# A change to a kernel

A Trainium2 kernel in raw Bass for eight cores. Each change is traced through the code before it is run; then its result is given, and at the end why.

## The inputs

From the reference program:

~~~python
D_MODEL = 2048
BATCH = 4
SEQ = 2048
DEPTH = 1
MEM_LEN = 256
HEAD_DIM = 128
NSA_HEADS = 8
NSA_KV_HEADS = 2
NSA_GROUP = NSA_HEADS // NSA_KV_HEADS
NSA_WIDTH = NSA_HEADS * HEAD_DIM
KV_WIDTH = NSA_KV_HEADS * HEAD_DIM
N_BRANCH = 3
CONV_WIDTH = D_MODEL - NSA_WIDTH
CONV_KERNEL = 31
CMP_LEN = 32
CMP_STRIDE = 16
SEL_BLK = 64
N_SEL = 16
WINDOW = 512
Q_BLOCK = 128
SEL_Q_CHUNK = 64
MEM_HEADS = 4
MEM_WIDTH = MEM_HEADS * HEAD_DIM
FFN_HIDDEN = -(-8 * D_MODEL // (3 * 256)) * 256
IN_SIZES = (NSA_WIDTH, KV_WIDTH, KV_WIDTH, KV_WIDTH, KV_WIDTH, KV_WIDTH, KV_WIDTH, N_BRANCH * NSA_HEADS, 2 * CONV_WIDTH)
IN_WIDTH = sum(IN_SIZES)
NEG_INF = -1e30
FORCE_BONUS = 1e3
kernel_name = 'hymba_nsa_conformer_hybrid_block'
def setup_inputs(seed: int = 0) -> dict:
    key = jax.random.key(seed)
    ks = jax.random.split(key, 40)
    f32 = jnp.float32
    def nrm(k, shape, scale):
        return jax.random.normal(k, shape, f32) * scale
    def gain(k, n):
        return 1.0 + 0.01 * jax.random.normal(k, (DEPTH, n), f32)
    L, dh = DEPTH, HEAD_DIM
    return {
        'x': nrm(ks[0], (BATCH, SEQ, D_MODEL), 1.0),
        'mem': nrm(ks[1], (BATCH, MEM_LEN, D_MODEL), 1.0),
        'norm_mix': gain(ks[2], D_MODEL),
        'w_in': nrm(ks[3], (L, D_MODEL, IN_WIDTH), D_MODEL ** -0.5),
        'gate_b': nrm(ks[4], (L, N_BRANCH * NSA_HEADS), 0.01),
        'q_norm': gain(ks[5], dh),
        'k_norm_cmp': gain(ks[6], dh),
        'k_norm_slc': gain(ks[7], dh),
        'k_norm_win': gain(ks[8], dh),
        'cmp_pos_k': nrm(ks[9], (L, CMP_LEN, dh), 0.1),
        'cmp_pos_v': nrm(ks[10], (L, CMP_LEN, dh), 0.1),
        'cmp_k_w1': nrm(ks[11], (L, CMP_LEN * dh, dh), (CMP_LEN * dh) ** -0.5),
        'cmp_k_w2': nrm(ks[12], (L, dh, dh), dh ** -0.5),
        'cmp_v_w1': nrm(ks[13], (L, CMP_LEN * dh, dh), (CMP_LEN * dh) ** -0.5),
        'cmp_v_w2': nrm(ks[14], (L, dh, dh), dh ** -0.5),
        'conv_w': nrm(ks[15], (L, CONV_KERNEL, CONV_WIDTH), CONV_KERNEL ** -0.5),
        'conv_b': nrm(ks[16], (L, CONV_WIDTH), 0.01),
        'conv_ln_g': gain(ks[17], CONV_WIDTH),
        'conv_ln_b': nrm(ks[18], (L, CONV_WIDTH), 0.01),
        'w_out': nrm(ks[19], (L, NSA_WIDTH + CONV_WIDTH, D_MODEL), (NSA_WIDTH + CONV_WIDTH) ** -0.5),
        'norm_mem_q': gain(ks[20], D_MODEL),
        'norm_mem_kv': gain(ks[21], D_MODEL),
        'w_mq': nrm(ks[22], (L, D_MODEL, MEM_WIDTH), D_MODEL ** -0.5),
        'w_mk': nrm(ks[23], (L, D_MODEL, MEM_WIDTH), D_MODEL ** -0.5),
        'w_mv': nrm(ks[24], (L, D_MODEL, MEM_WIDTH), D_MODEL ** -0.5),
        'mq_norm': gain(ks[25], dh),
        'mk_norm': gain(ks[26], dh),
        'w_mo': nrm(ks[27], (L, MEM_WIDTH, D_MODEL), MEM_WIDTH ** -0.5),
        'norm_ffn': gain(ks[28], D_MODEL),
        'w_gate': nrm(ks[29], (L, D_MODEL, FFN_HIDDEN), D_MODEL ** -0.5),
        'w_up': nrm(ks[30], (L, D_MODEL, FFN_HIDDEN), D_MODEL ** -0.5),
        'w_down': nrm(ks[31], (L, FFN_HIDDEN, D_MODEL), FFN_HIDDEN ** -0.5),
    }
~~~

## The kernel

This version passes the check below. Parts that the changes do not touch are left out, as marked.

~~~python
import numpy as np
import ml_dtypes
from contextlib import ExitStack
import concourse.bass as bass
import concourse.mybir as mybir
from concourse.bass_utils import run_bass_kernel_spmd
F32 = mybir.dt.float32
BF16 = mybir.dt.bfloat16
AF = mybir.ActivationFunctionType
ALU = mybir.AluOpType
NPBF = ml_dtypes.bfloat16
D = 2048
TQ = 1024
TC = 2048
NH = 8
# ... lines 16 to 22 left out
PV_NMIX, PV_NMQ, PV_NMKV, PV_NFFN = 0, 16, 32, 48
PV_QN, PV_KNC, PV_KNS, PV_KNW, PV_MQN, PV_MKN = 64, 65, 66, 67, 68, 69
PV_CB, PV_LNG, PV_LNB = 70, 78, 86
# ... lines 26 to 29 left out
NPV = PV_AB + 128
# ... lines 31 to 34 left out
NPH = 4
# ... lines 36 to 53 left out
WBLOCKS = _wblocks()
# ... lines 55 to 65 left out
def _add(d, tok):
    cur = d.get(tok.sem.id)
# ... lines 68 to 78 left out
class Eng:
# ... lines 80 to 91 left out
    def wait(self, tok):
# ... lines 93 to 96 left out
        if self.seen.get(tok.sem.id, 0) >= tok.val:
# ... lines 98 to 108 left out
class Scope:
# ... lines 110 to 112 left out
    def close(self):
        for off, n in self.blocks:
            self.K.arena_release(off, n)
        self.blocks = []
class Rot:
    def __init__(self, items):
        self.items = list(items)
        self.i = 0
    def next(self):
        it = self.items[self.i % len(self.items)]
        self.i += 1
        return it
class Kern:
# ... lines 126 to 130 left out
    def new_sem(self, name):
        self.nsem += 1
        return Sem(self.nc.alloc_semaphore(name=f"s{self.nsem}_{name}"))
    def buf(self, name):
        return Buf(name, self.fence)
    def free(self, bufs):
        for b in bufs:
            for t in b.w.values():
                _add(self.fence, t)
            for t in b.r.values():
                _add(self.fence, t)
# ... lines 142 to 156 left out
    def scope(self):
        return Scope(self)
    def tile(self, S, name, shape, dt, hi=False):
        esz = 4 if dt == F32 else 2
        nel = int(np.prod(shape[1:]))
        nb = (nel * esz + 63) // 64 * 64
        order = list(enumerate(self.afree))
        for i, (o, l) in (order[::-1] if hi else order):
            if l >= nb:
                if hi:
                    self.afree[i] = (o, l - nb)
                    o = o + l - nb
                else:
                    self.afree[i] = (o + nb, l - nb)
                if l == nb:
                    self.afree.pop(i)
                break
        else:
            raise RuntimeError(f"arena OOM allocating {name} {shape} ({nb}B); free={self.afree}")
        S.blocks.append((o, nb))
        self.apeak = max(self.apeak, o + nb)
        v = self.arena[:, o // 2:o // 2 + nel * esz // 2]
        if dt == F32:
            v = v.bitcast(F32)
        if len(shape) == 3:
            v = v.rearrange("p (a b) -> p a b", a=shape[1])
        elif len(shape) == 4:
            v = v.rearrange("p (a b c) -> p a b c", a=shape[1], b=shape[2])
        elif len(shape) == 5:
            v = v.rearrange("p (a b c d) -> p a b c d", a=shape[1], b=shape[2], c=shape[3])
        return v
    def _waits(self, E, r, w, pw):
# ... lines 189 to 215 left out
    def op(self, E, fn, r=(), w=(), pw=()):
        self._waits(E, r, w, pw)
        ins = fn()
        tok = E.issue(ins)
        self._upd(tok, r, w, pw)
        return tok
    def dma(self, Q, out, in_, r=(), w=(), pw=(), owner=None, **kw):
        self._waits(Q, r, w, pw)
        if owner is None:
            owner = (list(w) + list(pw) + list(r))[0]
        if owner.dsem is None:
            owner.dsem = self.new_sem("d" + owner.name)
        ins = Q.eng.dma_start(out=out, in_=in_, **kw)
        owner.dcnt += 16
        ins.then_inc(owner.dsem.h, 16)
        tok = Tok(owner.dsem, owner.dcnt, None)
        self._upd(tok, r, w, pw)
        return tok
    def mark(self, name):
        self.marks.append((name, self.PE.nins, self.ACT.nins, self.DVE.nins))
    def build(self):
# ... lines 237 to 246 left out
        self.xo = dr("xo", [D, TQ])
# ... lines 248 to 253 left out
        self.PE = Eng(self, nc.tensor, "pe", is_pe=True)
        self.ACT = Eng(self, nc.scalar, "act")
        self.DVE = Eng(self, nc.vector, "dve")
        self.POOL = Eng(self, nc.gpsimd, "pool")
        self.SP = Eng(self, nc.sync, "sp")
        PE, ACT, DVE, POOL, SP = self.PE, self.ACT, self.DVE, self.POOL, self.SP
        op, dma = self.op, self.dma
        self.arena_init()
        psum = es.enter_context(nc.psum_tensor("psum", [128, 4096], F32))
        self.bank = []
        self.bankb = []
# ... lines 265 to 268 left out
        bank, bankb = self.bank, self.bankb
        G = self.scope()
        pvec = self.tile(G, "pvec", [128, NPV], F32)
        pvb = self.buf("pvec")
        cid = self.tile(G, "cid", [128, 256], BF16)
        cidb = self.buf("cid")
        eps = self.tile(G, "eps", [128, 8], F32)
        epsb = self.buf("eps")
        dma(SP, pvec[:, :], self.pvec_d, w=[pvb])
        dma(SP, cid[:, :], self.cbf_d[:, CB_ID:CB_ID + 256], w=[cidb])
        op(DVE, lambda: nc.vector.memset(eps[:, 0:1], 1e-6), w=[epsb])
        op(DVE, lambda: nc.vector.memset(eps[:, 1:2], 1e-5), pw=[epsb])
        op(DVE, lambda: nc.vector.tensor_scalar(out=eps[:, 2:3], in0=pvec[:, PV_QN:PV_QN + 1], scalar1=DH ** -0.5, scalar2=None, op0=ALU.mult), r=[pvb], pw=[epsb])
        op(DVE, lambda: nc.vector.tensor_scalar(out=eps[:, 3:4], in0=pvec[:, PV_MQN:PV_MQN + 1], scalar1=DH ** -0.5, scalar2=None, op0=ALU.mult), r=[pvb], pw=[epsb])
        ident = cid[:, 0:128]
        ones = cid[:, 128:256]
        epsm = self.tile(G, "epsm", [128, 128], BF16)
        epsmb = self.buf("epsm")
        op(DVE, lambda: nc.vector.memset(epsm[:, :], 1e-6), w=[epsmb])
        op(DVE, lambda: nc.vector.memset(eps[:, 4:5], 1e-12), pw=[epsb])
        NSLOT = 6
        wslot = [self.tile(G, f"wslot{i}", [128, 4096], BF16) for i in range(NSLOT)]
        wslotb = [self.buf(f"wslot{i}") for i in range(NSLOT)]
# ... lines 292 to 304 stand in the diff
        self.wheld = []
        def wget():
            i = self.wcur
            self.wcur += 1
# ... lines 309 to 325 stand in the diff
        wg = self.tile(G, "wg", [128, 16, 24], BF16)
        wgb = self.buf("wg")
        w2 = self.tile(G, "w2", [128, 2, 128], BF16)
        w2b = self.buf("w2")
        kmnT = self.tile(G, "kmnT", [128, 4, 256], BF16)
        kmnTb = [self.buf(f"kmnT{h}") for h in range(4)]
        vm = self.tile(G, "vm", [128, 2, 512], BF16)
        vmb = self.buf("vm")
        rot_proj = Rot([0, 1, 2, 3])
        rot_ssq = Rot([4, 5])
        rot_tr = Rot([6, 7])
        self.flip = 0
        def evac_engine():
            self.flip ^= 1
            return ACT if self.flip else DVE
        def copy_op(E, out, in_, r, w=(), pw=()):
            if E is ACT:
                return op(ACT, lambda: nc.scalar.copy(out=out, in_=in_), r=r, w=w, pw=pw)
            return op(E, lambda: E.eng.tensor_copy(out=out, in_=in_), r=r, w=w, pw=pw)
        def sq_bufs(S, n):
            return [self.tile(S, f"sqx{j}", [128, 4, n], BF16) for j in range(2)], [self.buf(f"sqx{j}") for j in range(2)]
        def fm_sumsq(sqs, src, srcbufs, n, si, halves=1):
            sqx, sqxb = sqs
            def sq(k4):
                j = k4 % 2
                dst = sqx[j][:, :, 0:n]
                if halves > 1:
                    dst = dst.rearrange("p k (h t) -> p h k t", h=halves)
# ... lines 354 to 363 left out
        sqt = [self.tile(G, f"sqt{j}", [128, 512], BF16) for j in range(2)]
        sqtb = [self.buf(f"sqt{j}") for j in range(2)]
# ... lines 366 to 368 left out
        def pnorm(psi, n, gain_ap, gain_bufs, dst, dstb, extra=None):
# ... lines 370 to 401 left out
        A = self.scope()
        KnT = self.tile(A, "KnT", [128, 4, TC], BF16)
        KnTb = [[self.buf(f"KnT{i}_{c}") for c in range(4)] for i in range(4)]
        Vaug = self.tile(A, "Vaug", [128, 16, 4, NV], BF16)
        Vaugb = [self.buf(f"Vaug{i}") for i in range(16)]
# ... lines 407 to 470 left out
        n1.pop(0)()
        sched = {0: n1}
        n2, n3 = xnorm_steps(2), xnorm_steps(3)
        for i_, st in enumerate(n2):
            sched.setdefault(6 + i_, []).append(st)
# ... lines 476 to 480 left out
        for pair in ((0, 1), (2, 3)):
            for k_, (c0, kind) in enumerate(kvblocks):
                if pair[0] == 0:
                    kvw.append(wget())
                for c in pair:
                    kv_block(c, kind, k_, both=(k_ == 0))
                    for st in sched.get(sec, []):
                        st()
                    sec += 1
                if pair[0] == 2:
# ... lines 491 to 497 stand in the diff
        cbf = self.tile(A, "cbf", [128, CB_ID], BF16)
        cbb = self.buf("cbf")
        dma(SP, cbf[:, :], self.cbf_d[:, 0:CB_ID], w=[cbb])
        op(DVE, lambda: nc.vector.tensor_copy(out=Vaug[:, 0:2, :, 128:129].rearrange("p a b o -> p (a b) o"), in_=cbf[:, CB_REAL:CB_REAL + 1].unsqueeze(1).broadcast_to([128, 8, 1])), r=[cbb], w=Vaugb[0:2])
        MH = self.scope()
        hmT = self.tile(MH, "hmT", [128, 16, 256], BF16)
        hmTb = [self.buf(f"hmT{k}") for k in range(16)]
        rm = self.tile(MH, "rm", [128, 256], F32)
        rmb = self.buf("rm")
        sqm = sq_bufs(MH, 256)
        dma(POOL, hmT[:, :, :], self.memk.rearrange("p (k t) -> p k t", k=16), w=hmTb, owner=hmTb[0])
        own = lambda tc: (lambda kc: H[:, 1, 2 * tc:2 * tc + 2, kc, :])
        ownb = lambda tc: (lambda kc: [hTb[2 * tc][kc], hTb[2 * tc + 1][kc]])
        self.mark("q_proj")
        msi = rot_tr.next()
        msteps = fm_sumsq(sqm, lambda k4: hmT[:, k4 * 4:(k4 + 1) * 4, :], lambda k4: hmTb[k4 * 4:(k4 + 1) * 4], 256, msi)
        def mfin():
            fm_rstd(msi, 256, rm, rmb)
            for k in range(16):
                op(DVE, lambda: nc.vector.scalar_tensor_tensor(out=hmT[:, k, :], in0=hmT[:, k, :], scalar=pvec[:, PV_NMKV + k:PV_NMKV + k + 1], in1=rm[:, :], op0=ALU.mult, op1=ALU.mult), r=[rmb, pvb], w=[hmTb[k]])
# ... lines 518 to 567 left out
        kcmpb = self.buf("kcmpT")
        vcaug = self.tile(A, "vcaug", [128, 2, NVC], BF16)
        vcaugb = self.buf("vcaug")
# ... lines 571 to 582 left out
        def compress_steps(kind):
            st = {}
            def mm(g):
# ... lines 586 to 595 left out
                src = kcvcT[:, kind * 2 + g, :, :]
# ... lines 597 to 611 left out
        for j4 in range(4):
# ... lines 613 to 618 left out
            for cc in range(2):
                ch = j4 * 2 + cc
                for seg in range(3):
# ... lines 622 to 636 left out
                    op(DVE, lambda: nc.vector.tensor_tensor(out=hv, in0=ph(bank[pa][:, 0:n]), in1=sgv, op=ALU.mult), r=[bankb[pa], rttb[j]], pw=[hglub[ch]])
            for i_ in iab:
                wrel_i(i_)
        flush(0)
        P1.close()
        self.free([b for l in hTb for b in l] + [htailb, gtmpb])
        CK.close()
        self.free(kcvcb + [posbfb, posbb] + h1b)
        self.mark("attn")
        XS = self.scope()
        X = self.tile(XS, "X", [128, 8, 4, 288], BF16, hi=True)
        Xb = self.buf("X")
        for f in range(NPH):
            for s_ in range(4):
                dma(SP, X[f * 32:(f + 1) * 32, :, s_, :], hglu[s_ * 32:(s_ + 1) * 32, :, f, :, :].rearrange("p c s u -> p c (s u)"), r=hglub, pw=[Xb], owner=Xb)
        AT = self.scope()
        M = self.tile(AT, "selM", [128, 16, 512], BF16)
        Mb = self.buf("selM")
        bonus = self.tile(AT, "bonus", [128, 4, 32], F32)
# ... lines 656 to 667 stand in the diff
        oc0b = [self.buf(f"oc0_{j}") for j in range(2)]
        ocb = [self.tile(AT, f"ocb{j}", [128, 4, 128], BF16) for j in range(2)]
        ocbb = [self.buf(f"ocb{j}") for j in range(2)]
        rot_ocb = Rot([0, 1])
        rot_tmp = Rot([0, 1])
        imp = self.tile(AT, "imp", [128, 4, 32], F32)
        impb = self.buf("imp")
        sc2 = self.tile(AT, "sc2", [128, 4, 32], F32)
        sc2b = self.buf("sc2")
        m8 = self.tile(AT, "m8", [128, 16], F32)
        m8b = self.buf("m8")
        selbf = self.tile(AT, "selbf", [128, 4, 32], BF16)
        selbfb = self.buf("selbf")
        selT = self.tile(AT, "selT", [128, 512], BF16)
        selTb = self.buf("selT")
        scrb = [self.buf(f"scr{g}") for g in range(2)]
        rdt = [self.tile(AT, f"rd{j}", [128, 8], F32) for j in range(4)]
        rdb = [self.buf(f"rd{j}") for j in range(4)]
        rot_rd = Rot([0, 1, 2, 3])
# ... lines 687 to 708 left out
        def finish(b0, nv, h, tc, br, oc, ocbuf, mode, dst=None, dstb=None):
# ... lines 710 to 714 left out
            if br == 0:
                op(DVE, lambda: nc.vector.tensor_scalar(out=rv, in0=O[:, :, :, 128], scalar1=1e-30, scalar2=None, op0=ALU.max), r=ob, w=[rdb[rj]])
                op(DVE, lambda: nc.vector.reciprocal(out=rd[:, 0:4], in_=rd[:, 0:4]), w=[rdb[rj]])
            else:
                op(DVE, lambda: nc.vector.reciprocal(out=rv, in_=O[:, :, :, 128]), r=ob, w=[rdb[rj]])
            op(DVE, lambda: nc.vector.tensor_tensor(out=rd[:, 4:8], in0=rd[:, 0:4], in1=gates[:, tc * 4:tc * 4 + 4, h * 3 + br], op=ALU.mult), r=[gatesb], w=[rdb[rj]])
            f = rd[:, 4:8].rearrange("p (b j) -> p b j", b=2).unsqueeze(3).broadcast_to([128, 2, 2, 128])
            if mode == "first":
                op(DVE, lambda: nc.vector.tensor_tensor(out=oc[:, :, :].rearrange("p (b j) n -> p b j n", b=2), in0=O[:, :, :, 0:128], in1=f, op=ALU.mult), r=ob + [rdb[rj]], w=[ocbuf])
            else:
                tj = rot_tmp.next()
                op(DVE, lambda: nc.vector.tensor_tensor(out=rtt[tj][:, :].rearrange("p (b j n) -> p b j n", b=2, j=2), in0=O[:, :, :, 0:128], in1=f, op=ALU.mult), r=ob + [rdb[rj]], w=[rttb[tj]])
                ocf = oc[:, :, :].rearrange("p j n -> p (j n)")
                if mode == "add":
                    op(DVE, lambda: nc.vector.tensor_tensor(out=ocf, in0=ocf, in1=rtt[tj][:, :], op=ALU.add), r=[rttb[tj]], w=[ocbuf])
                else:
                    op(DVE, lambda: nc.vector.tensor_tensor(out=dst[:, :, :].rearrange("p j n -> p (j n)"), in0=ocf, in1=rtt[tj][:, :], op=ALU.add), r=[rttb[tj], ocbuf], w=[dstb])
# ... lines 732 to 747 stand in the diff
                    if jobs[done][3] and done == n - L:
                        break
                    jobs[done][1](pjs[done])
                    done += 1
                for it in list(later):
                    it[0] -= 1
                    if it[0] <= 0:
                        later.remove(it)
                        it[1]()
            assert done == len(jobs)
            while later:
                later.pop(0)[1]()
        jobs = []
        def cmp_job(g, h, tc, oc, ocbuf, post=None):
            nv = NVC if tc == 1 else NV
            st = {}
            def sc():
                st["b0"] = rot_O.next()
                si = rot_S.next()
                op(PE, lambda: nc.tensor.matmul(bank[si][:, :], lhsT=kcmpT[:, g, :], rhs=qnT[:, h, tc * 512:(tc + 1) * 512], start=True, stop=False), r=[kcmpb, qnTb[h][tc]], w=[bankb[si]])
# ... lines 768 to 772 left out
            def pvf(pj):
# ... lines 774 to 776 left out
                if tc == 1:
# ... lines 778 to 780 left out
                    src = acc_view(b0, nv)[:, :, :, 129:161]
# ... lines 782 to 790 left out
        def branch_jobs(g, h, tc, br, oc, ocbuf):
# ... lines 792 to 797 left out
            for n_, dl in enumerate(dls):
# ... lines 799 to 813 left out
                def mask(pj, dl=dl, j0=j0):
                    pvw = Pt[pj][:, j0 * 128:512]
                    if win:
                        if dl == 4:
                            op(DVE, lambda: nc.vector.tensor_tensor(out=pvw, in0=pvw, in1=WIN[:, j0 * 128:512], op=ALU.mult), r=[cbb], w=[Ptb[pj]])
                    elif tc == 0 or dl == 0:
                        pass
                    else:
                        md = mdiag(dl, j0)
                        if md is not None:
                            p4 = pvw.rearrange("p (b j n) -> p b j n", j=2, n=128) if j0 == 0 else pvw.rearrange("p (j n) -> p j n", n=128)
                            op(DVE, lambda: nc.vector.tensor_tensor(out=p4, in0=p4, in1=md, op=ALU.mult), r=[Mb], w=[Ptb[pj]])
                        else:
                            for j in range(j0, 4):
                                pw_ = Pt[pj][:, j * 128:(j + 1) * 128]
                                op(DVE, lambda: nc.vector.tensor_tensor(out=pw_, in0=pw_, in1=M[:, qts[j] - dl, j * 128:(j + 1) * 128], op=ALU.mult), r=[Mb], w=[Ptb[pj]])
                def pvf(pj, dl=dl, j0=j0, n_=n_, last=last):
                    b0 = st["b0"]
                    vs = (2 if win else 0) + g
                    pv(pj, j0, b0, lambda j: Vaug[:, qts[j] - dl, vs, :], lambda j: [Vaugb[qts[j] - dl]], NV, n_ == 0, last)
                    if last:
                        if win:
                            finish(b0, NV, h, tc, 2, oc, ocbuf, "add")
                        else:
# ... lines 838 to 844 stand in the diff
                                copy_op(evac_engine(), catA[:, h, tc * 512:(tc + 1) * 512].rearrange("p (f n) -> p f n", f=NPH), tv[:, 0:512].rearrange("p (n f) -> p f n", f=NPH), r=[bankb[tb2]], w=[catTb[h][tc]])
                            later.append([9, outT])
                jobs.append((sc, pvf, mask, n_ == 0))
        def topk(g):
            op(DVE, lambda: nc.vector.tensor_tensor(out=imp[:, :, :], in0=imp[:, :, :], in1=bonus[:, :, :], op=ALU.add), r=[bonusb], w=[impb])
            def one(j):
                op(DVE, lambda: nc.vector.max(out=m8[:, 0:8], in_=imp[:, j, :]), r=[impb], w=[m8b])
                op(DVE, lambda: nc.vector.match_replace(out=sc2[:, j, :], in_to_replace=m8[:, 0:8], in_values=imp[:, j, :], imm_value=-3.0e38), r=[impb, m8b], w=[sc2b])
                op(DVE, lambda: nc.vector.max(out=m8[:, 8:16], in_=sc2[:, j, :]), r=[sc2b], w=[m8b])
                op(DVE, lambda: nc.vector.tensor_scalar(out=selbf[:, j, :], in0=imp[:, j, :], scalar1=m8[:, 15:16], scalar2=None, op0=ALU.is_ge), r=[impb, m8b], w=[selbfb])
# ... lines 855 to 861 stand in the diff
                copy_op(DVE, selT[0:32, :], tbv[0:32, 0:512], r=[bankb[tb]], w=[selTb])
                dma(SP, self.selscr[g], selT[0:32, :], r=[selTb], w=[scrb[g]])
                for b_ in range(2):
                    row = self.selscr[g][b_:b_ + 1, :]
                    src = bass.AP(tensor=row.tensor, offset=row.offset, ap=[[0, 64], [1024, 16], [1, 512]])
                    dma(SP, M[b_ * 64:(b_ + 1) * 64, :, :], src, r=[scrb[g]], w=[Mb] if b_ == 0 else [], pw=[] if b_ == 0 else [Mb], owner=Mb)
            later.append([11, mbuild])
        for g in range(2):
            c1 = lambda hl: cmp_job(g, 4 * g + hl, 1, oc1[hl], oc1b[hl], post=(lambda g=g: topk(g)) if hl == 3 else None)
            c1(0)
            for hl in range(4):
                h = 4 * g + hl
                o_, ob_ = oc0[hl % 2], oc0b[hl % 2]
                cmp_job(g, h, 0, o_, ob_)
                branch_jobs(g, h, 0, 2, o_, ob_)
                c1(1 if hl == 0 else 3) if hl < 2 else None
                branch_jobs(g, h, 0, 1, o_, ob_)
                c1(2) if hl == 0 else None
            for hl in range(4):
                branch_jobs(g, 4 * g + hl, 1, 2, oc1[hl], oc1b[hl])
            for hl in range(4):
# ... lines 883 to 903 stand in the diff
        stat_bank = {(0, 0): 4, (0, 1): 5, (1, 0): 6, (1, 1): 7}
        mean = [self.tile(CV, f"mean{t}", [128, 512], F32) for t in range(2)]
        meanb = [self.buf(f"mean{t}") for t in range(2)]
        rstd = [self.tile(CV, f"rstd{t}", [128, 512], F32) for t in range(2)]
        rstdb = [self.buf(f"rstd{t}") for t in range(2)]
        t1 = [self.tile(CV, f"t1_{j}", [128, 512], F32) for j in range(2)]
        t1b = [self.buf(f"t1_{j}") for j in range(2)]
        def ln_prep(tc):
            sb0, sb1 = stat_bank[(tc, 0)], stat_bank[(tc, 1)]
            mn, rs, mb, rb_ = mean[tc], rstd[tc], meanb[tc], rstdb[tc]
            op(DVE, lambda: nc.vector.tensor_scalar(out=mn[:, :], in0=bank[sb0][:, :], scalar1=1.0 / 1024, scalar2=None, op0=ALU.mult), r=[bankb[sb0]], w=[mb])
            op(DVE, lambda: nc.vector.tensor_tensor(out=rs[:, :], in0=mn[:, :], in1=mn[:, :], op=ALU.mult), r=[mb], w=[rb_])
            op(DVE, lambda: nc.vector.scalar_tensor_tensor(out=rs[:, :], in0=bank[sb1][:, :], scalar=1.0 / 1024, in1=rs[:, :], op0=ALU.mult, op1=ALU.subtract), r=[bankb[sb1]], w=[rb_])
            op(ACT, lambda: nc.scalar.activation(out=rs[:, :], in_=rs[:, :], func=AF.Ln, bias=eps[:, 1:2]), r=[epsb], w=[rb_])
# ... lines 918 to 930 stand in the diff
            def mm():
                for kind in range(2):
# ... lines 933 to 979 stand in the diff
            return acc
# ... lines 981 to 1002 stand in the diff
        xsq = [self.tile(M, f"xsq{j}", [128, 512], BF16) for j in range(3)]
        xsqb = [self.buf(f"xsq{j}") for j in range(3)]
        rot_xsq = Rot([0, 1, 2])
        rot_o2 = Rot([0, 1, 2, 3, 4, 5])
        pend = []
        for j in range(4):
            wB, wBb = wget()
            iB = self.wheld[-1]
            for tc in range(2):
# ... lines 1012 to 1031 stand in the diff
        msx = [self.tile(M2, f"msx{t}", [128, 512], BF16) for t in range(2)]
        msxb = [self.buf(f"msx{t}") for t in range(2)]
        for tc in range(2):
            op(ACT, lambda: nc.scalar.activation(out=msx[tc][:, :], in_=bank[ms_bank[tc]][:, :], func=AF.Copy, scale=1.0 / D), r=[bankb[ms_bank[tc]]], w=[msxb[tc]])
        qmnT = self.tile(M2, "qmnT", [128, 4, TQ], BF16)
        qmnTb = [[self.buf(f"qmnT{h}_{t}") for t in range(2)] for h in range(4)]
        omT = self.tile(M2, "omT", [128, 4, TQ], BF16)
        omTb = [[self.buf(f"omT{h}_{t}") for t in range(2)] for h in range(4)]
        Pm = [self.tile(M2, f"Pm{j}", [128, 2, 512], BF16) for j in range(2)]
        Pmb = [[self.buf(f"Pm{j}_{m}") for m in range(2)] for j in range(2)]
        rlm = [self.tile(M2, f"rlm{j}", [128, 512], F32) for j in range(2)]
        rlmb = [self.buf(f"rlm{j}") for j in range(2)]
        h3T, h3Tb = h2T, h2Tb
        wmq = [wget(), wget()]
        wmo = [wget(), wget()]
        rot_pj = Rot([0, 1])
        rot_sc = Rot([2, 3])
        rot_mi = Rot([0, 1])
        def mq(h, tc):
            wt, wb = wmq[h // 2]
            psi = rot_pj.next()
            for kc in range(16):
                op(PE, lambda: nc.tensor.matmul(bank[psi][:, :], lhsT=wt[:, kc, (h % 2) * 128:(h % 2 + 1) * 128], rhs=h2T[tc][kc // 4][:, kc % 4, :], start=(kc == 0), stop=(kc == 15)), r=[wb, h2Tb[tc][kc]], w=[bankb[psi]])
            pnorm(psi, 512, eps[:, 3:4], [epsb], qmnT[:, h, tc * 512:(tc + 1) * 512], qmnTb[h][tc], extra=(msx[tc][:, :], msxb[tc]))
        def ma_s(h, tc):
            j = rot_mi.next()
            for mt in range(2):
                si = rot_sc.next()
                op(PE, lambda: nc.tensor.matmul(bank[si][:, :], lhsT=kmnT[:, h, mt * 128:(mt + 1) * 128], rhs=qmnT[:, h, tc * 512:(tc + 1) * 512], start=True, stop=True), r=[kmnTb[h], qmnTb[h][tc]], w=[bankb[si]])
                op(ACT, lambda: nc.scalar.activation(out=Pm[j][:, mt, :], in_=bank[si][:, :], func=AF.Exp), r=[bankb[si]], w=[Pmb[j][mt]])
            return j
        def ma_o(h, tc, j):
            ob, lb = 6, 7
            for mt in range(2):
                op(PE, lambda: nc.tensor.matmul(bank[lb][:, :], lhsT=ones, rhs=Pm[j][:, mt, :], start=(mt == 0), stop=(mt == 1)), r=[Pmb[j][mt], cidb], w=[bankb[lb]])
            for mt in range(2):
                op(PE, lambda: nc.tensor.matmul(bank[ob][:, :], lhsT=vm[:, mt, h * 128:(h + 1) * 128], rhs=Pm[j][:, mt, :], start=(mt == 0), stop=(mt == 1)), r=[Pmb[j][mt], vmb], w=[bankb[ob]])
            op(ACT, lambda: nc.scalar.activation(out=rlm[j][:, :], in_=bank[lb][:, :], func=AF.Ln), r=[bankb[lb]], w=[rlmb[j]])
            op(ACT, lambda: nc.scalar.activation(out=rlm[j][:, :], in_=rlm[j][:, :], func=AF.Exp, scale=-1.0), w=[rlmb[j]])
            op(DVE, lambda: nc.vector.tensor_tensor(out=omT[:, h, tc * 512:(tc + 1) * 512], in0=bank[ob][:, :], in1=rlm[j][:, :], op=ALU.mult), r=[bankb[ob], rlmb[j]], w=[omTb[h][tc]])
        rot_mo = Rot([0, 1, 2, 3])
        r3 = [self.tile(M3, f"r3_{t}", [128, 512], F32) for t in range(2)]
# ... lines 1074 to 1080 stand in the diff
            st_ = {}
            for n in range(6):
                if n < 4:
                    mq(n, tc)
                if n >= 2:
                    ma_o(n - 2, tc, st_[n - 2])
                flush(0)
                if 1 <= n <= 4:
                    st_[n - 1] = ma_s(n - 1, tc)
                for _ in range(4):
                    if h3:
                        h3.pop(0)()
            if tc == 1:
                wrel(2)
            pend = []
            for d in range(16):
                psi = rot_mo.next()
# ... lines 1098 to 1122 left out
        for jb in range(22):
# ... lines 1124 to 1126 left out
            for tc in range(2):
                for cc in range(2):
# ... lines 1129 to 1134 left out
                    if jb == 0 and tc == 0:
                        for _ in range(8):
                            h3.pop(0)()
                    sj = rot_sgt.next()
                    op(ACT, lambda: nc.scalar.activation(out=sgt[sj][:, :], in_=bank[pg][:, :], func=AF.Silu), r=[bankb[pg]], w=[sgtb[sj]])
                    op(DVE, lambda: nc.vector.tensor_tensor(out=actT[aj][:, cc, tc * 512:(tc + 1) * 512], in0=bank[pu][:, :], in1=sgt[sj][:, :], op=ALU.mult), r=[bankb[pu], sgtb[sj]], w=[actTb[aj][cc][tc]])
            wrel(2, newest=True)
            wdt, wdb = wget()
            dheld.append((aj, wdt, wdb))
            if jb % 2 == 0:
                continue
            for d in range(16):
                for tc in range(2):
                    psi = rot_mo.next()
                    n_ = 0
                    for (a_, wd_, wdb_) in dheld:
                        for cc in range(2):
                            op(PE, lambda: nc.tensor.matmul(bank[psi][:, :], lhsT=wd_[:, cc, d * 128:(d + 1) * 128], rhs=actT[a_][:, cc, tc * 512:(tc + 1) * 512], start=(n_ == 0), stop=(n_ == 3)), r=[wdb_, actTb[a_][cc][tc]], w=[bankb[psi]])
                            n_ += 1
# ... lines 1154 to 1160 stand in the diff
        self.mark("out")
        for sem, val in self.outtoks:
            SP.eng.wait_ge(sem.h, val)
        return nc
def _bf(a):
    return np.ascontiguousarray(a.astype(np.float32)).astype(NPBF)
def _own_pos():
    n = np.arange(TQ)
    return 512 * (n // 256) + 256 + n % 256
def _consts(s):
    first_real = 0 if s == 1 else 256
    slopes = 2.0 ** (-(np.arange(NH) + 1.0))
# ... lines 1173 to 1231 left out
def _conv_taps(I):
    cw = np.asarray(I["conv_w"], np.float32)[0].reshape(31, 8, 4, 32)
# ... lines 1234 to 1300 left out
~~~

## The check

Each version is built for the chip and then run in the instruction-level simulator with its race detector on. The run must end, and the outputs must be finite and agree with the reference within bounds. A version can fail by a data race, a semaphore race, a deadlock, NaN or inf, wrong values, a read of memory that it has not written, or a refusal by the build. The simulator fills memory that was never written with NaN and refuses most reads of bytes that still belong to an earlier tile.

## Change 1, to the kernel above

~~~diff
--- before.py
+++ after.py
@@ -292,13 +292,20 @@
         self.wq = []
         self.wnext_issue = 0
         self.wreleased = set()
+        self.wfree = list(range(NSLOT))
+        self.wslot_of = {}
+        self.lent = (4, 5)
+        conv0 = [b[0][0] for b in WBLOCKS].index("conv")
         def wissue(upto=10 ** 9):
             while self.wnext_issue < min(upto, len(self.wq)):
                 i = self.wnext_issue
-                if i >= NSLOT and (i - NSLOT) not in self.wreleased:
+                ok = [s for s in self.wfree if i < conv0 or s not in self.lent]
+                if not ok:
                     break
                 n_ = self.wq[i][0] * self.wq[i][1]
-                s_ = i % NSLOT
+                s_ = ok[0]
+                self.wfree.remove(s_)
+                self.wslot_of[i] = s_
                 dma(POOL, wslot[s_][:, 0:n_], self.wall[i, :, 0:n_], w=[wslotb[s_]])
                 self.wnext_issue += 1
         self.wcur = 0
@@ -309,17 +316,20 @@
             wissue()
             assert i < self.wnext_issue, "weight block not issuable: too many blocks held"
             self.wheld.append(i)
-            s_ = i % NSLOT
+            s_ = self.wslot_of[i]
             shp = self.wq[i]
             return wslot[s_][:, 0:shp[0] * shp[1]].rearrange("p (k n) -> p k n", k=shp[0]), wslotb[s_]
         def wrel_i(i):
             self.wheld.remove(i)
             self.wreleased.add(i)
+            self.wfree.append(self.wslot_of[i])
             wissue()
         def wrel(n=None, newest=False):
             n = len(self.wheld) if n is None else n
             for _ in range(n):
-                self.wreleased.add(self.wheld.pop(-1 if newest else 0))
+                i = self.wheld.pop(-1 if newest else 0)
+                self.wreleased.add(i)
+                self.wfree.append(self.wslot_of[i])
             wissue()
         kvblocks = [(C_KC, "kc"), (C_VC, "vc"), (C_KSL, "ksl"), (C_KW, "kw"), (C_VSL, "vsl"), (C_VW, "vw")]
         self.wq = [shp for _, shp in WBLOCKS]
@@ -491,7 +501,8 @@
                     wrel(1)
         S0.close()
         self.free(sq0[1] + rxb + [b for l in hTb for b in l])
-        qnT = self.tile(A, "qnT", [128, NH, TQ], BF16)
+        CT = self.scope()
+        qnT = self.tile(CT, "qnT", [128, NH, TQ], BF16)
         qnTb = [[self.buf(f"qnT{h}_{c}") for c in range(2)] for h in range(NH)]
         gates = self.tile(A, "gates", [128, 8, 24], F32)
         gatesb = self.buf("gates")
@@ -656,12 +667,11 @@
         bonusb = self.buf("bonus")
         dma(SP, bonus[:, :, :], self.bonus_d.rearrange("p (i n) -> p i n", i=4), w=[bonusb])
         NP_ = 8
-        Pt = [self.tile(AT, f"Pt{j}", [128, 512], BF16) for j in range(NP_)]
-        Ptb = [self.buf(f"Pt{j}") for j in range(NP_)]
+        Pt = [self.tile(AT, f"Pt{j}", [128, 512], BF16) for j in range(NP_ - 2)] + sqt
+        Ptb = [self.buf(f"Pt{j}") for j in range(NP_ - 2)] + sqtb
         rot_P = Rot(range(NP_))
         rot_S = Rot([0, 1, 6])
         rot_O = Rot([2, 4])
-        rot_T = Rot([7])
         oc1 = [self.tile(AT, f"oc1_{j}", [128, 4, 128], F32) for j in range(4)]
         oc1b = [self.buf(f"oc1_{j}") for j in range(4)]
         oc0 = [self.tile(AT, f"oc0_{j}", [128, 4, 128], F32) for j in range(2)]
@@ -732,16 +742,72 @@
             return rj
         HG.close()
         self.free(hglub)
-        CT = self.scope()
-        catA = self.tile(CT, "catA", [128, 8, TQ], BF16, hi=True)
-        catTb = [[self.buf(f"catT{c}_{t}") for t in range(2)] for c in range(16)]
+        catA = qnT
+        catTb = qnTb + [[self.buf(f"catT{c}_{t}") for t in range(2)] for c in range(8)]
+        assert all(i in self.wfree for i in self.lent)
+        self.free([wslotb[i] for i in self.lent])
+        CV = self.scope()
+        cvp_ = [wslot[i][:, :].bitcast(F32).rearrange("p (c t) -> p c t", c=2) for i in self.lent]
+        cvp_ += [self.tile(CV, f"cv{j}", [128, 2, TQ], F32) for j in range(2)]
+        cvx = lambda ch, tc: cvp_[ch // 2][:, ch % 2, tc * 512:(tc + 1) * 512]
+        cvb_ = [[self.buf(f"cv{c}_{t}") for t in range(2)] for c in range(8)]
+        stg = [self.tile(AT, f"stg{j}", [128, 512], F32) for j in range(2)]
+        stgb = [self.buf(f"stg{j}") for j in range(2)]
+        xres = [[None, None] for _ in range(16)]
+        xrb = [[None, None] for _ in range(16)]
+        xorder = [(4 * j + dd, tc) for j in range(4) for tc in range(2) for dd in range(4)]
+        def xres_load(d, tc):
+            xres[d][tc] = self.tile(G, f"xres{d}_{tc}", [128, 512], F32, hi=True)
+            xrb[d][tc] = self.buf(f"xres{d}_{tc}")
+            dma(SP, xres[d][tc], self.xo[d * 128:(d + 1) * 128, tc * 512:(tc + 1) * 512], w=[xrb[d][tc]])
+        cst = {}
+        def conv_mm(n, m0, m1):
+            cp, s_ = n // 4, n % 4
+            for q in range(m0, m1):
+                b2, m = q // 9, q % 9
+                bi = 2 * n + b2
+                if bi % 3 == 0 and m == 0:
+                    if cst:
+                        wrel_i(cst["i"])
+                    cst["w"] = wget()
+                    cst["i"] = self.wheld[-1]
+                cw, cwb = cst["w"]
+                Xv = X[:, 2 * cp + b2, s_, :].rearrange("p (s u) -> p s u", s=4)
+                op(PE, lambda: nc.tensor.matmul(bank[7][:, b2 * 256:(b2 + 1) * 256], lhsT=cw[:, bi % 3, m * 128:(m + 1) * 128], rhs=Xv[:, :, m:m + 64], start=(m == 0 and b2 == 0), stop=(m == 8), skip_group_check=True), r=[cwb, Xb], w=[bankb[7]])
+        def conv_evac(n):
+            cp, s_ = n // 4, n % 4
+            j = n % 2
+            copy_op(evac_engine(), stg[j][:, :], bank[7][:, :], r=[bankb[7]], w=[stgb[j]])
+            for f in range(NPH):
+                dst = cvp_[cp][s_ * 32:(s_ + 1) * 32, :, :].rearrange("p c (t f n) -> p c t f n", t=2, f=NPH)[:, :, :, f, :]
+                src = stg[j][f * 32:(f + 1) * 32, :].rearrange("p (c t n) -> p c t n", c=2, t=2)
+                dma(SP, dst, src, r=[stgb[j]], pw=[b for c in range(2) for b in cvb_[2 * cp + c]], owner=cvb_[2 * cp][0])
+        def conv_end():
+            wrel_i(cst["i"])
+            XS.close()
+            self.free([Xb])
+            for d, tc in xorder[0:9]:
+                xres_load(d, tc)
+        fill = []
+        for n in range(16):
+            for q in range(0, 18, 3):
+                fill.append(lambda n=n, q=q: conv_mm(n, q, q + 3))
+            fill.append(lambda n=n: conv_evac(n))
+            fill.append(lambda: None)
+        fill.append(conv_end)
         later = []
         def run_jobs(jobs, L=5, D=3):
             pjs = []
             done = 0
+            F0, F1 = 36, len(jobs) - 16
+            nf = len(fill)
+            emitted = 0
             for n in range(len(jobs) + L + 2):
                 if n < len(jobs):
                     pjs.append(jobs[n][0]())
+                while fill and n >= F0 and emitted < nf * (n - F0 + 1) / (F1 - F0):
+                    fill.pop(0)()
+                    emitted += 1
                 if 0 <= n - D < len(jobs) and jobs[n - D][2] is not None:
                     jobs[n - D][2](pjs[n - D])
                 while done < len(jobs) and done <= n - L:
@@ -838,7 +904,7 @@
                             cj = rot_ocb.next()
                             finish(b0, NV, h, tc, 1, oc, ocbuf, "last", ocb[cj], ocbb[cj])
                             def outT():
-                                tb2 = rot_T.next()
+                                tb2 = rot_S.next()
                                 tv = bank[tb2].bitcast(BF16)
                                 for j in range(4):
                                     op(PE, lambda: nc.tensor.transpose(out=tv[:, j * 128:(j + 1) * 128], in_=ocb[cj][:, j, :], identity=ident), r=[ocbb[cj], cidb], w=[bankb[tb2]])
@@ -855,7 +921,7 @@
             for j in range(4):
                 later.append([1 + 2 * j, lambda j=j: one(j)])
             def mbuild():
-                tb = rot_T.next()
+                tb = rot_S.next()
                 tbv = bank[tb].bitcast(BF16)
                 for j in range(4):
                     op(PE, lambda: nc.tensor.transpose(out=tbv[0:32, j * 128:(j + 1) * 128], in_=selbf[:, j, :], identity=ident), r=[selbfb, cidb], w=[bankb[tb]])
@@ -883,21 +949,13 @@
                 branch_jobs(g, 4 * g + hl, 1, 1, oc1[hl], oc1b[hl])
         run_jobs(jobs)
         AT.close()
-        self.free([bonusb, impb, sc2b, m8b, selbfb, selTb, Mb] + Ptb + oc1b + oc0b + ocbb + rdb)
+        self.free([bonusb, impb, sc2b, m8b, selbfb, selTb, Mb] + Ptb[0:NP_ - 2] + oc1b + oc0b + ocbb + rdb + stgb)
         A.close()
-        self.free([b for l in KnTb for b in l] + Vaugb + [b for l in qnTb for b in l] + [gatesb, kcmpb, vcaugb, cbb])
-        self.mark("conv")
-        CV = self.scope()
-        xres = [None, None]
-        xrb = [[None, None] for _ in range(16)]
-        def xres_load(tc):
-            xres[tc] = self.tile(G, f"xres{tc}", [128, 16, 512], F32, hi=(tc == 0))
-            for d in range(16):
-                xrb[d][tc] = self.buf(f"xres{d}_{tc}")
-                dma(SP, xres[tc][:, d, :], self.xo[d * 128:(d + 1) * 128, tc * 512:(tc + 1) * 512], w=[xrb[d][tc]])
-        xres_load(0)
-        cv = self.tile(CV, "cv", [128, 8, TQ], F32)
-        cvb_ = [[self.buf(f"cv{c}_{t}") for t in range(2)] for c in range(8)]
+        self.free([b for l in KnTb for b in l] + Vaugb + [gatesb, kcmpb, vcaugb, cbb])
+        self.mark("w_out")
+        for d, tc in xorder[9:]:
+            xres_load(d, tc)
+        catB = self.tile(CT, "catB", [128, 8, TQ], BF16)
         cvs = [self.tile(CV, f"cvs{j}", [128, 2, 512], BF16) for j in range(2)]
         cvsb = [self.buf(f"cvs{j}") for j in range(2)]
         rot_cvs = Rot([0, 1])
@@ -918,13 +976,12 @@
             op(ACT, lambda: nc.scalar.activation(out=rs[:, :], in_=rs[:, :], func=AF.Exp, scale=-0.5), w=[rb_])
         def ln_chunk(tc, ch):
             j = ch % 2
-            op(DVE, lambda: nc.vector.scalar_tensor_tensor(out=t1[j][:, :], in0=cv[:, ch, tc * 512:(tc + 1) * 512], scalar=pvec[:, PV_CB + ch:PV_CB + ch + 1], in1=mean[tc][:, :], op0=ALU.add, op1=ALU.subtract), r=[cvb_[ch][tc], meanb[tc], pvb], w=[t1b[j]])
+            op(DVE, lambda: nc.vector.scalar_tensor_tensor(out=t1[j][:, :], in0=cvx(ch, tc), scalar=pvec[:, PV_CB + ch:PV_CB + ch + 1], in1=mean[tc][:, :], op0=ALU.add, op1=ALU.subtract), r=[cvb_[ch][tc], meanb[tc], pvb], w=[t1b[j]])
             op(DVE, lambda: nc.vector.tensor_tensor(out=t1[j][:, :], in0=t1[j][:, :], in1=rstd[tc][:, :], op=ALU.mult), r=[rstdb[tc]], w=[t1b[j]])
             op(ACT, lambda: nc.scalar.activation(out=catB[:, ch, tc * 512:(tc + 1) * 512], in_=t1[j][:, :], func=AF.Silu, scale=pvec[:, PV_LNG + ch:PV_LNG + ch + 1], bias=pvec[:, PV_LNB + ch:PV_LNB + ch + 1]), r=[t1b[j], pvb], w=[catTb[8 + ch][tc]])
-        cvp = []
         def cv_stats(ch, tc):
             sj = rot_cvs.next()
-            src = cv[:, ch, tc * 512:(tc + 1) * 512]
+            src = cvx(ch, tc)
             cb1 = pvec[:, PV_CB + ch:PV_CB + ch + 1]
             op(DVE, lambda: nc.vector.tensor_scalar(out=cvs[sj][:, 0, :], in0=src, scalar1=cb1, scalar2=None, op0=ALU.add), r=[cvb_[ch][tc], pvb], w=[cvsb[sj]])
             op(ACT, lambda: nc.scalar.activation(out=cvs[sj][:, 1, :], in_=src, func=AF.Square, bias=cb1), r=[cvb_[ch][tc], pvb], pw=[cvsb[sj]])
@@ -933,47 +990,13 @@
                     sb_ = stat_bank[(tc, kind)]
                     op(PE, lambda: nc.tensor.matmul(bank[sb_][:, :], lhsT=ones, rhs=cvs[sj][:, kind, :], start=(ch == 0), stop=(ch == 7)), r=[cvsb[sj], cidb], w=[bankb[sb_]])
             return mm
-        pend = []
-        cw = None
-        for n in range(16):
-            cp, s_ = n // 4, n % 4
-            psi = rot_proj.next()
-            for b2 in range(2):
-                bi = 2 * n + b2
-                if bi % 3 == 0:
-                    if cw is not None:
-                        wrel(1)
-                    cw, cwb = wget()
-                Xv = X[:, 2 * cp + b2, s_, :].rearrange("p (s u) -> p s u", s=4)
-                for m in range(9):
-                    op(PE, lambda: nc.tensor.matmul(bank[psi][:, b2 * 256:(b2 + 1) * 256], lhsT=cw[:, bi % 3, m * 128:(m + 1) * 128], rhs=Xv[:, :, m:m + 64], start=(m == 0 and b2 == 0), stop=(m == 8), skip_group_check=True), r=[cwb, Xb], w=[bankb[psi]])
-            while len(pend) > 0:
-                pend.pop(0)()
-            if cvp:
-                pend.append(cv_stats(*cvp.pop(0)))
-            for f in range(NPH):
-                dstv = cv[s_ * 32:(s_ + 1) * 32, 2 * cp:2 * cp + 2, :].rearrange("p c (t f n) -> p c t f n", t=2, f=NPH)[:, :, :, f, :]
-                srcv = bank[psi][f * 32:(f + 1) * 32, :].rearrange("p (c t n) -> p c t n", c=2, t=2)
-                copy_op(ACT if n % 2 else DVE, dstv, srcv, r=[bankb[psi]], pw=cvb_[2 * cp] + cvb_[2 * cp + 1])
-            if s_ == 3:
-                cvp += [(2 * cp + c, t) for c in range(2) for t in range(2)]
-        while cvp or pend:
-            while pend:
-                pend.pop(0)()
-            if cvp:
-                pend.append(cv_stats(*cvp.pop(0)))
-        wrel(1)
-        XS.close()
-        self.free([Xb])
-        catB = self.tile(CT, "catB", [128, 8, TQ], BF16)
-        self.mark("w_out")
         ms_bank = [6, 7]
         def add_res(psi, d, tc):
-            dst = xres[tc][:, d, :]
+            dst = xres[d][tc][:, :]
             op(DVE, lambda: nc.vector.tensor_tensor(out=dst, in0=bank[psi][:, :], in1=dst, op=ALU.add), r=[bankb[psi]], w=[xrb[d][tc]])
         def sq_res(d, tc):
             j = rot_xsq.next()
-            src = xres[tc][:, d, :]
+            src = xres[d][tc][:, :]
             op(ACT, lambda: nc.scalar.activation(out=xsq[j][:, :], in_=src, func=AF.Square), r=[xrb[d][tc]], w=[xsqb[j]])
             def acc():
                 op(PE, lambda: nc.tensor.matmul(bank[ms_bank[tc]][:, :], lhsT=ones, rhs=xsq[j][:, :], start=(d == 0), stop=(d == 15)), r=[xsqb[j], cidb], w=[bankb[ms_bank[tc]]])
@@ -981,22 +1004,38 @@
         def wo(psi, wt, wb, cat, c0, dd, tc, start, stop):
             for kc in range(8):
                 op(PE, lambda: nc.tensor.matmul(bank[psi][:, :], lhsT=wt[:, kc, dd * 128:(dd + 1) * 128], rhs=cat[:, kc, tc * 512:(tc + 1) * 512], start=(start and kc == 0), stop=(stop and kc == 7)), r=[wb, catTb[c0 + kc][tc]], w=[bankb[psi]])
-        ln_prep(0)
-        ln_prep(1)
-        lnq = [(tc, ch) for tc in range(2) for ch in range(8)]
-        wA = []
-        wAi = []
-        for j in range(4):
-            wA.append(wget())
-            wAi.append(self.wheld[-1])
-            for dd in range(4):
-                psi = rot_proj.next()
-                wo(psi, wA[j][0], wA[j][1], catA, 0, dd, 0, True, True)
-                ln_chunk(*lnq.pop(0))
-                add_res(psi, 4 * j + dd, 0)
+        chains = [(j, tc, dd) for j in range(4) for tc in range(2) for dd in range(4)]
+        stats = [(ch, tc) for tc in range(2) for ch in range(8)]
+        post = {}
+        for ch in range(8):
+            post.setdefault(10 + ch, []).append(lambda ch=ch: ln_chunk(0, ch))
+            post.setdefault(19 + ch, []).append(lambda ch=ch: ln_chunk(1, ch))
+        post.setdefault(9, []).append(lambda: ln_prep(0))
+        post.setdefault(18, []).append(lambda: ln_prep(1))
+        pend = []
+        wA = None
+        for i, (j, tc, dd) in enumerate(chains):
+            if tc == 0 and dd == 0:
+                if wA is not None:
+                    wrel_i(iA)
+                wA = wget()
+                iA = self.wheld[-1]
+            psi = rot_proj.next()
+            wo(psi, wA[0], wA[1], catA, 0, dd, tc, True, True)
+            while pend:
+                pend.pop(0)()
+            if stats:
+                pend.append(cv_stats(*stats.pop(0)))
+            for fn in post.get(i, []):
+                fn()
+            add_res(psi, 4 * j + dd, tc)
+        wrel_i(iA)
         CV.close()
-        self.free([b for l in cvb_ for b in l] + cvsb + meanb + rstdb + t1b)
-        xres_load(1)
+        self.free([b for l in cvb_ for b in l] + cvsb + meanb + rstdb + t1b + [b for l in qnTb for b in l])
+        for i in self.lent:
+            wslotb[i] = self.buf(f"wslot{i}r")
+        self.lent = ()
+        wissue()
         M = self.scope()
         h2T = [[self.tile(M, f"h2T{t}_{i}", [128, 4, 512], BF16) for i in range(4)] for t in range(2)]
         h2Tb = [[self.buf(f"h2T{k}_{t}") for k in range(16)] for t in range(2)]
@@ -1012,20 +1051,17 @@
                 for dd in range(4):
                     d = 4 * j + dd
                     psi = rot_o2.next()
-                    if tc == 1:
-                        wo(psi, wA[j][0], wA[j][1], catA, 0, dd, tc, True, False)
-                    wo(psi, wB, wBb, catB, 8, dd, tc, tc == 0, True)
+                    wo(psi, wB, wBb, catB, 8, dd, tc, True, True)
                     while len(pend) > 1:
                         pend.pop(0)()
                     add_res(psi, d, tc)
                     pend.append(sq_res(d, tc))
-                    op(ACT, lambda: nc.scalar.activation(out=h2T[tc][d // 4][:, d % 4, :], in_=xres[tc][:, d, :], func=AF.Copy, scale=pvec[:, PV_NMQ + d:PV_NMQ + d + 1]), r=[xrb[d][tc], pvb], w=[h2Tb[tc][d]])
-            wrel_i(wAi[j])
+                    op(ACT, lambda: nc.scalar.activation(out=h2T[tc][d // 4][:, d % 4, :], in_=xres[d][tc][:, :], func=AF.Copy, scale=pvec[:, PV_NMQ + d:PV_NMQ + d + 1]), r=[xrb[d][tc], pvb], w=[h2Tb[tc][d]])
             wrel_i(iB)
         while pend:
             pend.pop(0)()
         CT.close()
-        self.free([b for l in catTb for b in l])
+        self.free([b for l in catTb[8:] for b in l])
         self.mark("mem")
         M2 = self.scope()
         M3 = self.scope()
@@ -1074,7 +1110,7 @@
         r3b = [self.buf(f"r3_{t}") for t in range(2)]
         def h3_steps(tc):
             def one(k):
-                op(DVE, lambda: nc.vector.scalar_tensor_tensor(out=h3T[tc][k // 4][:, k % 4, :], in0=xres[tc][:, k, :], scalar=pvec[:, PV_NFFN + k:PV_NFFN + k + 1], in1=r3[tc][:, :], op0=ALU.mult, op1=ALU.mult), r=[xrb[k][tc], r3b[tc], pvb], w=[h3Tb[tc][k]])
+                op(DVE, lambda: nc.vector.scalar_tensor_tensor(out=h3T[tc][k // 4][:, k % 4, :], in0=xres[k][tc][:, :], scalar=pvec[:, PV_NFFN + k:PV_NFFN + k + 1], in1=r3[tc][:, :], op0=ALU.mult, op1=ALU.mult), r=[xrb[k][tc], r3b[tc], pvb], w=[h3Tb[tc][k]])
             return [lambda k=k: one(k) for k in range(16)]
         h3 = []
         for tc in range(2):
@@ -1154,7 +1190,7 @@
                     add_res(psi, d, tc)
                     if jb == 21:
                         ob_ = self.buf(f"out{d}_{tc}")
-                        dma(SP, self.y[d * 128:(d + 1) * 128, tc * 512:(tc + 1) * 512], xres[tc][:, d, :], r=[xrb[d][tc]], owner=ob_)
+                        dma(SP, self.y[d * 128:(d + 1) * 128, tc * 512:(tc + 1) * 512], xres[d][tc][:, :], r=[xrb[d][tc]], owner=ob_)
                         self.outtoks.append((ob_.dsem, ob_.dcnt))
             dheld = []
             wrel()
~~~

### Trace

1. Hunks in order.
- Weight stream: `i % NSLOT` becomes `wfree`, `wslot_of` and `lent = (4, 5)`.
- `wget`, `wrel_i` and `wrel` follow the new map.
- `qnT` moves from scope A to the new scope CT.
- `Pt`/`Ptb` take `sqt`/`sqtb` as their last two entries, and `rot_T` (bank 7) goes.
- After `HG.close()`: `catA = qnT`; `cvp_` is made from slots 4 and 5 plus two tiles; new `stg`, `xres` per (d, tc), `conv_mm`, `conv_evac`, `conv_end`, `fill`.
- `run_jobs` drains `fill`. `outT` and `mbuild` use `rot_S`.
- The frees after attention change; `xres` loads are split 9 and 23; `catB` moves earlier.
- `ln_chunk` and `cv_stats` read `cvx`; the old convolution loop goes.
- `w_out` becomes 32 chains on `catA`, then the lent slots come back.
- The wB loop starts its own groups; the remaining reads use `xres[d][tc]`.

2. Slots. For i < conv0 any free slot is legal; from conv0 on only 0 to 3. Each issue removes its slot, each release appends it, and `wslotb[s_]` orders a reload behind PE's reads. The convolution has 32 bi values, three to a block, so 11 blocks; one is held and up to three are prefetched. `wget` for wA holds one and wB holds one. No wget finds its block unissuable. The assert on 4 and 5 needs all earlier blocks released; the old loop's `wrel(1)` popped the oldest held block as if it were `cw`, which fits that. The form of WBLOCKS that `conv0` indexes is left out.

3. Lent slots. `self.free([wslotb[i] ...])` precedes `self.buf(f"cv...")`, so the cv buffers inherit the tokens of the last weight DMAs and PE reads. A slot holds 4096 bf16 = 8192 bytes = 2 x 1024 F32, matching `c=2`. On return, `cvb_` is freed before `wslotb[i] = self.buf(...)`, and `lent = ()` precedes `wissue()`. This closes.

4. `catA = qnT`. Can outT overwrite queries still needed? For (h, 0) the order is cmp, win, slc; for (h, 1) it is cmp, win, slc too. `outT` is queued at the last slc `pvf`, when every score matmul of that pair has been emitted. The copy has `w=[catTb[h][tc]]`, which is `qnTb[h][tc]`, so it waits for those PE reads. The free of `qnTb` follows the last `catA` read in the chains. Closed.

5. Bank 7. With `rot_T` gone, attention uses `rot_S` 0, 1, 6 and `rot_O` 2 and 4, each with its neighbour. conv_mm n = 0: q = 0 has `start=True` and clears the bits of the whole bank. q = 9 (b2 = 1, m = 0) has start False and finds clear bits in columns 256 to 511, so it overwrites; the Trainium skill's "PSUM — Partial Sum Buffer" gives this idiom. conv_evac reads the bank and the next start waits for it through `w=[bankb[7]]`. Closed.

6. Fill timing. `emitted < nf * (n - F0 + 1) / (F1 - F0)` reaches nf = 16 x 8 + 1 = 129 at n = F1 - 1, so all pieces are emitted before the jobs end. Blocks change at bi = 0, 3, ..., 30, at m = 0, and q steps of 3 do not straddle b2. Waits name only tokens emitted earlier, so no cycle forms.

7. conv_evac operands. `stg[j]` is [128, 512] F32. Source rows f*32..+32 are viewed as (c 2, t 2, n 128) and the destination rows s_*32..+32 as (c, t, f, n) with f fixed. Both sides are 32 x 2 x 2 x 128, with partitions in dim 0 only. PSUM goes out by ACT or DVE, and DMA touches SBUF only. Legal.

8. conv_evac semaphores. The lines are `dma(SP, dst, src, r=[stgb[j]], pw=[...], owner=cvb_[2 * cp][0])`, and in `dma`: `owner.dcnt += 16`, `tok = Tok(owner.dsem, owner.dcnt, None)`. By hand for cp = 0:
- n = 0, j = 0: four DMAs with tokens 16, 32, 48, 64; they read `stg[0]`.
- n = 1, j = 1: four DMAs with tokens 80, 96, 112, 128, same semaphore; they read `stg[1]`.
- n = 2, j = 0: the copy into `stg[0]` has `w=[stgb[0]]`, so it must wait for readers of `stg[0]`: semaphore >= 64.

Question: does 64 mean that the four DMAs of n = 0 have finished? The n = 1 DMAs depend on the copy into `stg[1]` and on cvb_ as partial writers. Their source names nothing of `stg[0]`, and the four DMAs within one n already share `pw` on the same buffers without being readers of each other's result. The body of `_waits` is left out, so whether `pw` waits for earlier `pw` DMAs is not printed. The kernel's own use suggests it does not: the X loads use `pw` for parallel pieces, and `eps` columns too.

9. With the n = 1 DMAs in flight, what can the count be? Each DMA adds 16 as sixteen separate +1 writes, one for each of the SDMA engines it runs on. Fifteen engines may have posted five increments (four for n = 0 and one for n = 1) while one has posted none: 75 >= 64. The wait passes while that engine's share of `stg[0]` is unread. "DMA: Bandwidth & Descriptors" in the Trainium skill says exactly this: two DMAs in flight sharing one semaphore let the later one's completions fill the count, and being on one queue does not order completion. So the wait can be met by different increments.

10. Is another wait between them? The n = 2 copy waits for bank 7's matmuls and for `stgb[0]`. PE's n = 2 matmuls wait for the n = 1 copy out of bank 7, which says nothing about n = 0's DMAs. A middle trip, n = 6: `stg[0]` was read by n = 4 (cp = 1, tokens 16 to 64), and n = 5 adds 80 to 128 on the same semaphore; the same hole. At n = 5 the wait is on cp = 0's final value 256 (n = 3), plain since nothing follows on that semaphore. At n = 4 it is on n = 2's 192 with n = 3 behind it; open again. Last, n = 15: `stg[1]` was read by n = 13, token 128, with n = 14's 144 to 192 possible beforehand.

11. Do the other shared owners have this shape? `Xb` covers 16 DMAs but every reader waits for 256. `Mb` covers two and its readers wait for the later. In both, the waited value is the last one issued. The new code is where a printed wait falls on a middle value with later DMAs of the same semaphore issued ahead of it.

12. X to xres. X is 8 x 4 x 288 x 2 = 18432 bytes, nine xres tiles of 2048. `self.free([Xb])` precedes the loads, so they wait for PE. Closed.

13. Statistics. tc 0 matmuls are emitted at i = 1 to 8 and `ln_prep(0)` at 9; tc 1 at 9 to 16 and `ln_prep(1)` at 18. Banks 4 to 7 do not meet `rot_proj` 0 to 3. `catB` is complete by i = 26, before wB. `cvx` reads wait for each cp's last count, 256. The wB groups now start and stop on `catB` alone, and `add_res` adds each half once; the sum is unchanged.

14. Space. Attention adds 16384 + 4096 and drops 2048 + 16384, net +2048; the arena size is left out.

15. Weighing. Values, layouts, banks and slots hold. The fault met first is the staging wait at n = 2: semaphore >= 64 can be met by the n = 1 DMAs' increments while an n = 0 DMA still reads `stg[0]`. It is present on most trips. The data overwrite behind it depends on schedule, but the ambiguous wait stands in the program, so the forecast is a semaphore race, with a pass possible only if DMAs sharing a queue are taken as completing in order or `pw` serialises them.

Verdict before the run: it fails with a semaphore race (chance of passing: 30 in 100).

### Result

The version failed with a semaphore race.

~~~text
SemaphoreRace: Activation (I-5181) waits for semaphore $137 s38_dcv0_0 >= 64, which can be met by SP (I-4727) (incremented it to 16), SP (I-4728) (incremented it to 32), SP (I-4729) (incremented it to 48), SP (I-4730) (incremented it to 64) and also by SP (I-4949) (incremented it to 80), SP (I-4950) (incremented it to 96), SP (I-4951) (incremented it to 112), SP (I-4952) (incremented it to 128): on hardware the wait may pass after either.
~~~

## Trying a fix

Steps 8 to 10 found this: `s38_dcv0_0` is the semaphore of `cvb_[0][0]`, 16 to 64 are the n = 0 DMAs, 80 to 128 those of n = 1. The repair needs one completion semaphore per staging tile, so that reuse of the tile orders its increments.

~~~diff
--- before.py
+++ after.py
@@ -782,5 +782,5 @@
                 dst = cvp_[cp][s_ * 32:(s_ + 1) * 32, :, :].rearrange("p c (t f n) -> p c t f n", t=2, f=NPH)[:, :, :, f, :]
                 src = stg[j][f * 32:(f + 1) * 32, :].rearrange("p (c t n) -> p c t n", c=2, t=2)
-                dma(SP, dst, src, r=[stgb[j]], pw=[b for c in range(2) for b in cvb_[2 * cp + c]], owner=cvb_[2 * cp][0])
+                dma(SP, dst, src, r=[stgb[j]], pw=[b for c in range(2) for b in cvb_[2 * cp + c]], owner=stgb[j])
         def conv_end():
             wrel_i(cst["i"])
~~~

Each next group on a staging semaphore follows the copy that waited for the previous group's full count. A late reader of `cvx` may wait for 128 while the semaphore stands higher; that is safe, because the later increments follow the counted ones. Two semaphores replace four and no space changes. The remaining risk is a later fault hidden by this stop, such as in the early-made `catTb` buffers of `catB`, which seem ordered through the statistics. Chance of passing: 81 in 100.

The patched version passed the check.

The pass confirms that `owner=stgb[j]` removes the race and that no fault stood behind it in this check; the patched version was not run on a chip. It cures the fault: only the semaphore is regrouped, and DMAs of the two staging tiles may still overlap. It gives up no part of the change, and the printed code shows no other place to mend. The doubt about `catTb` was not tested alone.

## Why change 1 failed

The Trainium skill's "DMA: Bandwidth & Descriptors" decides it: one semaphore per in-flight slot, because only the full increment means that the data has landed. Among DMA increments, one beyond a wait's count is safe only when it is ordered after the wait or after the increments counted.

Before the change these lines had no such DMAs: `copy_op` moved PSUM straight into `cv`.

On a chip the copy may overwrite `stg[0]` while a DMA still reads it, giving wrong convolution values (not run).

The trace in hindsight. Steps 8 to 10 decided it, and their counts hold.

Two side claims are false. Step 2 says "The assert on 4 and 5 needs all earlier blocks released", but `assert all(i in self.wfree for i in self.lent)` tests only the two lent slots, and a block held in slots 0 to 3 would not trip it. Step 11 says "`Mb` covers two" and that the waited value is the last one issued, but `topk(g)` runs for both values of `g`, so `Mb` covers four DMAs and the readers of the first group wait for 32 of 64. That middle wait is safe: the second group's first DMA has `w=[Mb]` and so comes after those readers, and its second DMA follows it on SP.

The message settles step 8's doubt: shared `pw` did not order the n = 1 DMAs behind those of n = 0. The patched version's pass shows that the arena holds step 14's +2048 bytes and that step 2's assert is met.

Step 8 rested on the left-out `_waits`, step 2 on the left-out form of WBLOCKS, and step 14 on the left-out arena size. Step 15 named no second fault, and the run showed none.

To carry over. When a change puts DMAs out of rotating staging tiles, check which buffer owns the completion semaphore. If two tiles in flight share it, a wait for a middle count that guards reuse of one tile can be met by the other tile's DMAs.
